# A change to a kernel

A Trainium2 kernel in raw Bass. Each change is traced through the code before it is run; then its result is given, and at the end why.

## The inputs

From the reference program:

~~~python
D_MODEL = 1024
BATCH = 1
SEQ = 256
DEPTH = 2
N_META = 16
N_A = DEPTH // 2
N_B = DEPTH - N_A
N_HEADS = 8
HEAD_DIM = D_MODEL // N_HEADS
D_FF = 2816
CONV_WIDTH = 3
BLOCK = 128
PAD = (-N_META) % BLOCK
LN_EPS = 1e-5
DEEPNORM_ALPHA = (2 * DEPTH) ** 0.25
DEEPNORM_BETA = (8 * DEPTH) ** -0.25
NEG_INF = -1e30
DEPTH_2 = 1
PAD_2 = BLOCK - N_META
EPS = 1e-6
NEG = -1e30
SSD_INNER = 2 * D_MODEL
SSD_HEADDIM = 64
SSD_HEADS = SSD_INNER // SSD_HEADDIM
SSD_GROUPS = 4
SSD_HPG = SSD_HEADS // SSD_GROUPS
SSD_STATE = 128
SSD_CONV = 4
SSD_XBC = SSD_INNER + 2 * SSD_GROUPS * SSD_STATE
ATT_HEADS = 16
ATT_KV_HEADS = 2
ATT_HEADDIM = 64
ATT_GQ = ATT_HEADS // ATT_KV_HEADS
WINDOW = 128
ATT_Q = ATT_HEADS * ATT_HEADDIM
ATT_KV = ATT_KV_HEADS * ATT_HEADDIM
REL_BUCKETS = 32
REL_MAX_DIST = 128
FFN_CONV = 3
N_BRANCH = 2
IN_WIDTHS = (SSD_INNER, SSD_XBC, SSD_HEADS, ATT_Q, ATT_KV, ATT_KV, D_MODEL, D_MODEL)
_drawn_inputs = setup_inputs
def setup_inputs(seed=0):
    out = dict(first_inputs(seed))
    for name, value in second_inputs(seed + 1).items():
        if name != "x":
            out[name + "_2"] = value
    return out
def setup_inputs(seed=0):
    import zlib
    import numpy as np
    out = dict(_drawn_inputs(seed))
    spreads = {}
    factors = {'ssd_conv_b_2': 7.92, 'attn_sinks_2': 8.0, 'gate_b_2': 2.719, 'ffn_conv_b_2': 8.0}
    for name, (base, spread) in spreads.items():
        noise = np.random.default_rng([zlib.crc32(name.encode()), seed]).standard_normal(out[name].shape)
        drawn = base * np.exp(spread * noise) if base else spread * noise
        out[name] = __import__('jax').numpy.asarray(drawn.astype(out[name].dtype))
    for name, factor in factors.items():
        out[name] = (out[name] * factor).astype(out[name].dtype)
    return out
~~~

## The kernel

This version passes the check below. Parts that the changes do not touch are left out, as marked.

~~~python
import math
from contextlib import ExitStack
import numpy as np
import concourse.bass as bass
from concourse import mybir
from concourse.alu_op_type import AluOpType as ALU
F32 = mybir.dt.float32
F32R = mybir.dt.float32r
ACT = mybir.ActivationFunctionType
AX = mybir.AxisListType
T = 272
NMETA = 16
D = 1024
KD = 8
FF = 2816
KF = 22
ALPHA = 4 ** 0.25
QT = ((0, 16), (16, 144), (144, 272))
ST = ((0, 128), (128, 256), (256, 272))
TS = 14
NV = T - TS
NEG = -1e30
STRIP = 384
MSTRIP = 288
# ... lines 25 to 31 left out
    def bucket(dist):
        d = np.maximum(dist, 0)
        big = 16 + (np.log(np.maximum(d, 16).astype(np.float32) / np.float32(16))
                    / np.float32(math.log(128 / 16)) * np.float32(16)).astype(np.int32)
        return np.where(d < 16, d, np.minimum(big, 31))
# ... lines 37 to 43 left out
PENDING = "freed by a side step that is still to come"
class Queue:
    def __init__(self, sem):
        self.items, self.sem, self.n = [], sem, 0
    def wait(self, *tickets):
        for t in tickets:
            if t is None:
                continue
            if isinstance(t, list):
                self.wait(*t)
            else:
                self.items.append(("wait", t[0], t[1]))
    def quiet(self, fn, *after):
        self.wait(*after)
        self.items.append(("run", fn, None, 0))
    def do(self, fn, *after):
        self.wait(*after)
        self.n += 1
        self.items.append(("run", fn, self.sem, 1))
        return (self.sem, self.n)
    def dma(self, fn, sem, *after):
        self.wait(*after)
        self.items.append(("run", fn, sem, 16))
    def place(self):
        inner = Queue(None)
        self.items.append(("place", inner))
        return inner
# ... lines 71 to 83 left out
def program(nc, A, out, scratch):
    ctx = ExitStack()
    with ctx:
        build(nc, A, out, scratch, ctx)
def build(nc, A, out, scratch, ctx):
    uid = [0]
    def sb(stack, shape, dt=F32):
        uid[0] += 1
        return stack.enter_context(nc.sbuf_tensor(f"t{uid[0]}", shape, dt))
    def sem(name):
        return ctx.enter_context(nc.semaphore(name))
    PE, AC, DV, GP, SP = (Queue(sem(f"s_{n}")) for n in ("pe", "act", "dve", "pool", "sp"))
    NR, NH, LA = 4, 3, 2
# ... lines 97 to 99 left out
    H = sb(ctx, [128, KD, T])
    XH = sb(ctx, [128, KD, T], F32R)
    XL = sb(ctx, [128, KD, T], F32R)
    PV = sb(ctx, [128, 4, 128])
# ... lines 104 to 109 left out
    RS = sb(ctx, [128, T])
    LNV = sb(ctx, [128, T])
    cc = sb(ctx, [128, 4])
    PS = [ctx.enter_context(nc.psum_tensor(f"ps{i}", [128, 512], F32)) for i in range(8)]
# ... lines 114 to 116 left out
    WF, FB, RB = sb(b1, [128, KD, 8]), sb(b1, [8, 1]), sb(b1, [32, 16])
    cstk = ExitStack()
    XC = sb(b1, [128, KD, T])
# ... lines 120 to 126 left out
    s_raw = [sem(f"s_raw{i}") for i in range(NR)]
    GP.wait((s_raw[0], 16))
    GP.dma(lambda e: e.dma_start(cm[:], A["c_cm"]), s_c)
    GP.dma(lambda e: e.dma_start(tri[:], A["c_tri"]), s_c)
    rows = [
        [("ln_gain", "l a (c p) -> (l a c) p"), ("ln_bias", "l a (c p) -> (l a c) p"),
# ... lines 133 to 141 left out
    for t, parts in enumerate(rows):
        for name, how in parts:
# ... lines 144 to 148 left out
            r0, n = nrow[t], v.shape[0]
            GP.dma(lambda e, t=t, r0=r0, n=n, v=v: e.dma_start(prow[r0:r0 + n, t, :], v), s_p)
            col[key] = (t, r0)
            nrow[t] += n
            n_p += 16
    def pc(key, i):
        t, r0 = col[key]
        return PV[:, t, r0 + i:r0 + i + 1]
    s_f, s_b = sem("s_f"), sem("s_b")
    GP.dma(lambda e: e.dma_start(WF[:], A["kv_w"][:, 2048:2056].rearrange("(k p) c -> p k c", p=128)), s_f)
    GP.dma(lambda e: e.dma_start(FB[:], A["f_bias"].rearrange("(p a) -> p a", a=1)), s_f)
    GP.dma(lambda e: e.dma_start(RB[:], A["rel_bias_2"]), s_f)
    m_c = DV.do(lambda e: e.memset(mean1[:], 1.0 / 1024))
    DV.do(lambda e: e.memset(mean5[:], 1.0 / 512))
# ... lines 163 to 201 left out
    def run_side(n):
        while n > 0 and side:
            side.pop(0)()
            n -= 1
    pair, ring, credit = [0], [(0, 2)], [0.0]
    cur = [0]
    def gemm(src, nk, c0, nch, xs, n0, n1, evac):
        pair[0] = (pair[0] + 1) % len(ring[0])
        b0 = cur[0] = ring[0][pair[0]]
        N = n1 - n0
# ... lines 212 to 214 left out
        for kg in range(0, nk, 8):
            g = min(8, nk - kg)
            n, hi, lo, ready = unit(src[kg * 128:(kg + g) * 128, c0:c0 + 128 * nch], g, 128 * nch)
            spots = [(AC.place(), DV.place())]
            if kg == 0:
# ... lines 220 to 250 left out
    def advance(share):
        if not side:
            credit[0] = 0.0
            return
        credit[0] += rate[0] * share / 24
        while credit[0] >= 1:
            credit[0] -= 1
            run_side(1)
    def drain():
        run_side(len(side) + 1000)
    def split(src, hi, lo, *after):
        a = AC.do(lambda e: e.activation(hi, src, ACT.Copy), *after)
        d = DV.do(lambda e: e.tensor_tensor(lo, src, hi.bitcast(F32), ALU.subtract), a, *after)
        return [a, d]
    def ptr(o, i, rows):
        return lambda e: e.transpose(o, i, ident[0:rows, 0:rows])
    def copy_act(o, i, scale=1.0):
        return lambda e: e.activation(o, i, ACT.Copy, scale=scale)
    def fn_act(o, i, f, **kw):
        return lambda e: e.activation(o, i, f, **kw)
    def tt(o, a, b, op):
        return lambda e: e.tensor_tensor(o, a, b, op)
    def stt(o, a, s, b, op0, op1):
        return lambda e: e.scalar_tensor_tensor(out=o, in0=a, scalar=s, in1=b, op0=op0, op1=op1)
    def ts(o, a, s1, s2, op0, op1=None):
        if op1 is None:
            return lambda e: e.tensor_scalar(o, a, s1, None, op0)
        return lambda e: e.tensor_scalar(o, a, s1, s2, op0, op1)
    def mm(o, a, b, st=True, sp=True):
        return lambda e: e.matmul(o, a, b, start=st, stop=sp)
    def now():
        return [(q.sem, q.n) for q in (PE, AC, DV, GP) if q.n]
    xs = []
    h_t = [None] * KD
# ... lines 285 to 296 left out
    def params(t):
        n = nrow[t]
        k = PE.do(ptr(PS[6][:, 0:n], prow[0:n, t, :], n), (s_p, n_p), bank[6])
        bank[6] = AC.do(copy_act(PV[:, t, 0:n], PS[6][:, 0:n]), k)
        p_t.append(bank[6])
        prow_done.append(k)
    for t in range(4):
        side.append(lambda t=t: params(t))
    fence = now()
    cstk.close()
    R = sb(b1, [128, KD, T])
    SQ = sb(b1, [128, 4, T])
    KXH = sb(b1, [128, KD, T], F32R)
    KXL = sb(b1, [128, KD, T], F32R)
    r_free = [list(fence) + [prow_done]]
    acc_t, last_t = [None], [None]
    def residual(j, n0):
        def evac(ps, tk):
            free = []
            for m in range(2):
                k = 2 * j + m
                t = DV.do(stt(R[:, k, n0:T], H[:, k, n0:T], ALPHA, ps[m], ALU.mult, ALU.add),
                          tk[m], h_t[k], r_free[0])
                free.append(t)
# ... lines 321 to 330 left out
    def rstd(psum, tk, eps, n):
        a = AC.do(fn_act(LNV[:, 0:n], psum, ACT.Ln, bias=cc[:, eps:eps + 1]), tk, m_c)
        return a, AC.do(fn_act(RS[:, 0:n], LNV[:, 0:n], ACT.Exp, scale=-0.5), a)
    def layer_norm(i, hi, lo, n0=0, spread=False):
        drain()
        res, d, a1, c_t, t = [], [None] * KD, [None] * KD, [None] * 4, {}
        mean, var = PS[7][:, n0:T], PS[6][:, n0:T]
        def means():
            AC.do(fn_act(cc[:, 3:4], cc[:, 2:3], ACT.Ln), m_c)
            PE.quiet(mm(mean, mean1[:], LNV[:, n0:T], True, False), acc_t[0], bank[7])
            PE.quiet(mm(mean, mean1[:], R[:, 6, n0:T], False, False), last_t[0][0])
            t["mean"] = PE.do(mm(mean, mean1[:], R[:, 7, n0:T], False, True), last_t[0][1])
        def centre(j):
            s = slice(2 * j, 2 * j + 2)
            m = mean.unsqueeze(1).to_broadcast([128, 2, T - n0])
            c_t[j] = DV.do(tt(XC[:, s, n0:T], R[:, s, n0:T], m, ALU.subtract), t["mean"], r_free[0])
            q = slice(2 * (j % 2), 2 * (j % 2) + 2)
            t["sq", j] = AC.do(fn_act(SQ[:, q, n0:T], XC[:, s, n0:T], ACT.Square), c_t[j], t.get(("var", j - 2)))
            bank[7] = c_t[j]
        def variance(j):
            for k in (2 * j, 2 * j + 1):
                f = mm(var, mean1[:], SQ[:, k % 4, n0:T], k == 0, k == KD - 1)
                t["var", j] = PE.do(f, t["sq", j], bank[6] if k == 0 else None)
        def root():
            bank[6], t["r"] = rstd(var, t["var", 3], 0, T - n0)
        def scale(k):
            d[k] = DV.do(tt(XC[:, k, n0:T], XC[:, k, n0:T], RS[:, 0:T - n0], ALU.mult), t["r"], c_t[k // 2])
        def high(k):
            g, b = pc("ln_gain", 8 * i + k), pc("ln_bias", 8 * i + k)
            a1[k] = AC.do(fn_act(hi[:, k, n0:T], XC[:, k, n0:T], ACT.Identity, scale=g, bias=b), d[k], p_t)
        def whole(k):
            g, b = pc("ln_gain", 8 * i + k), pc("ln_bias", 8 * i + k)
            h_t[k] = AC.do(fn_act(H[:, k, n0:T], XC[:, k, n0:T], ACT.Identity, scale=g, bias=b), d[k])
            if hi is not None:
                l = DV.do(tt(lo[:, k, n0:T], H[:, k, n0:T], hi[:, k, n0:T].bitcast(F32), ALU.subtract), h_t[k])
                res.append((hi[:, k, :], lo[:, k, :], a1[k], l))
            if k == KD - 1:
                r_free[0] = [c_t[-1], t["var", 3], h_t[k], l if hi is not None else None]
# ... lines 369 to 377 left out
            drain()
        return res
    def ffn(wg, wu, wd, xs, n0=0):
        with ExitStack() as st:
            fence = now()
            HH, HL = sb(st, [128, KF, T], F32R), sb(st, [128, KF, T], F32R)
            SG = [sb(st, [128, 2, T]) for _ in range(2)]
            hid = []
            sg_t, hp_free = [None, None], [fence, fence]
            ring[0] = (0, 2, 4)
            for j in range(11):
                s = j % 2
                def evac_g(ps, tk):
                    sg_t[s] = [AC.do(fn_act(SG[s][:, m, n0:T], ps[m], ACT.Silu), tk[m], hp_free[s]) for m in range(2)]
                    return sg_t[s]
                def evac_u(ps, tk):
                    free = [DV.do(stt(SG[s][:, m, n0:T], SG[s][:, m, n0:T], 0.5, ps[m], ALU.mult, ALU.mult),
                                  tk[m], sg_t[s][m]) for m in range(2)]
                    hs = [split(SG[s][:, m, n0:T], HH[:, 2 * j + m, n0:T], HL[:, 2 * j + m, n0:T], free[m], fence)
                          for m in range(2)]
                    hp_free[s] = hs[0] + hs[1]
                    hid.extend((HH[:, 2 * j + m, :], HL[:, 2 * j + m, :], *hs[m]) for m in range(2))
                    return free
                gemm(wg, KD, 256 * j, 2, xs, n0, T, evac_g)
                gemm(wu, KD, 256 * j, 2, xs, n0, T, evac_u)
            drain()
            for j in range(4):
                gemm(wd, KF, 256 * j, 2, hid, n0, T, residual(j, n0))
            ring[0] = (0, 2)
    def short_conv(xs):
        with ExitStack() as st:
            fence = now()
            CH, CL = sb(st, [128, KD, T], F32R), sb(st, [128, KD, T], F32R)
            CT = [sb(st, [128, 2, T]) for _ in range(2)]
            Y = [sb(st, [128, 2, T]) for _ in range(2)]
            w_in = A["conv_w_in"][0]
            res = []
            u_free, y_free = [fence, fence], [fence, fence]
            ct, yt = [None], [None]
            for j in range(4):
                s = j % 2
                def evac_c(ps, tk):
                    ct[0] = [AC.do(copy_act(CT[s][:, m, :], ps[m]), tk[m], u_free[s]) for m in range(2)]
                    return ct[0]
                def evac_v(ps, tk):
                    u = [DV.do(tt(CT[s][:, m, :], CT[s][:, m, :], ps[m], ALU.mult), tk[m], ct[0][m]) for m in range(2)]
                    y = [DV.do(ts(Y[s][:, m, :], CT[s][:, m, :], pc("conv_w", 16 + 2 * j + m), None, ALU.mult),
                               u[m], p_t, y_free[s]) for m in range(2)]
                    for o in (1, 2):
                        y = [DV.do(stt(Y[s][:, m, o:T], CT[s][:, m, 0:T - o], pc("conv_w", 8 * (2 - o) + 2 * j + m),
                                       Y[s][:, m, o:T], ALU.mult, ALU.add), y[m]) for m in range(2)]
                    u_free[s] = y
                    yt[0] = y
                    return u
                def evac_b(ps, tk):
                    free = [DV.do(tt(Y[s][:, m, :], Y[s][:, m, :], ps[m], ALU.mult), tk[m], yt[0][m]) for m in range(2)]
                    hs = [split(Y[s][:, m, :], CH[:, 2 * j + m, :], CL[:, 2 * j + m, :], free[m], fence)
                          for m in range(2)]
                    y_free[s] = hs[0] + hs[1]
                    res.extend((CH[:, 2 * j + m, :], CL[:, 2 * j + m, :], *hs[m]) for m in range(2))
                    return free
                gemm(w_in, KD, 1024 + 256 * j, 2, xs, 0, T, evac_c)
                gemm(w_in, KD, 2048 + 256 * j, 2, xs, 0, T, evac_v)
                gemm(w_in, KD, 256 * j, 2, xs, 0, T, evac_b)
            for j in range(4):
                gemm(A["conv_w_out"][0], KD, 256 * j, 2, res, 0, T, residual(j, 0))
    ffn(A["ffn1_wg"][0], A["ffn1_wu"][0], A["ffn1_wd"][0], xs)
    xs = layer_norm(0, XH, XL)
    short_conv(xs)
    xs = layer_norm(1, XH, XL)
    ffn(A["ffn2_wg"][0], A["ffn2_wu"][0], A["ffn2_wd"][0], xs)
    kxs = layer_norm(2, KXH, KXL)
    fg = ExitStack()
    NCF = sb(fg, [128, T])
    NCH, NCL = sb(fg, [128, T], F32R), sb(fg, [128, T], F32R)
    CTT = sb(fg, [128, 3, 8])
    xf = XC[:, :, :].rearrange("p a c -> p (a c)")
    rf = R[:, :, :].rearrange("p a c -> p (a c)")
    CB = [xf[:, 0:528], xf[:, 528:1056]]
    Z8, L8 = xf[0:8, 1056:1328], xf[0:8, 1328:1600]
    XM, SMK = rf[0:16, 0:1024], rf[0:16, 1024:1024 + STRIP + MSTRIP]
    HOT = SQ[0:32, :, :].rearrange("p a c -> p (a c)")[:, 0:STRIP + MSTRIP]
    s_nc = []
    v = {}
    fence = now()
    GP.dma(lambda e: e.dma_start(XM, A["meta_tokens_2"]), s_b, fence)
    GP.dma(lambda e: e.dma_start(HOT, A["c_hot"]), s_b)
    GP.dma(lambda e: e.dma_start(SMK, A["c_smask"]), s_b)
    v["zero"] = [DV.do(lambda e, b=b: e.memset(b, 0.0), fence) for b in CB]
    def logits(k):
        v["t"] = PE.do(mm(PS[6][0:8, 0:T], WF[:, k, :], H[:, k, :], k == 0, k == KD - 1),
                       (s_f, 48), h_t[k], bank[6] if k == 0 else None)
    def logits_out():
        v["z"] = v["t"] = AC.do(fn_act(Z8, PS[6][0:8, 0:T], ACT.Identity, bias=FB[:, 0:1]), v["t"])
        bank[6] = v["z"]
    def softplus_steps(z, n, tmp, v):
        def s1():
            v["t"] = AC.do(fn_act(tmp, z, ACT.Abs), v["t"])
        def s2():
            v["t"] = AC.do(fn_act(tmp, tmp, ACT.Exp, scale=-1.0), v["t"])
        def s3():
            v["t"] = AC.do(fn_act(tmp, tmp, ACT.Ln, bias=cc[0:n, 2:3]), v["t"], m_c)
        return [s1, s2, s3]
    def log_gate():
        v["t"] = DV.do(stt(CB[0][0:8, 256:256 + T], Z8, 0.0, L8, ALU.min, ALU.subtract), v["t"], v["zero"])
    def cumsum_steps(bufs, n, v):
        def add(i, s):
            a, b = bufs[i], bufs[1 - i]
            v["t"] = DV.do(tt(b[0:n, 256:256 + T], a[0:n, 256:256 + T], a[0:n, 256 - s:256 - s + T], ALU.add), v["t"])
        return [lambda i=i: add(i % 2, 1 << i) for i in range(9)]
    C = CB[1][:, 256:256 + T]
    def gates_out():
        v["a"] = AC.do(fn_act(NCF[:], C, ACT.Copy, scale=-1.0), v["t"])
    def gates_split():
        s_nc.extend(split(NCF[:], NCH[:], NCL[:], v["a"]))
    def gates_T():
        for i, (q0, q1) in list(enumerate(QT))[1:]:
            k = PE.do(ptr(PS[6][0:q1 - q0, 8 * i:8 * i + 8], C[0:8, q0:q1], 8), v["t"], bank[6])
        bank[6] = AC.do(copy_act(CTT[:, 1:3, :], PS[6][:, 8:24].rearrange("p (a c) -> p a c", a=2)), k)
        s_nc.append(bank[6])
    def meta2():
        for k in range(KD):
            t = PE.do(ptr(PS[6][:, 16 * k:16 * k + 16], XM[:, k * 128:(k + 1) * 128], 16), (s_b, 48), bank[6])
        t = DV.do(lambda e: e.tensor_copy(H[:, :, 0:16], PS[6][:, 0:128].rearrange("p (k t) -> p k t", k=KD)),
                  t, v["z"])
        bank[6] = t
        h_t[:] = [[x, t] for x in h_t]
        r_free[0] = r_free[0] + [t] + s_nc
    WS = STRIP + MSTRIP
    sv = scratch
    def strips():
        k = PE.do(mm(PS[6][0:16, 0:STRIP], RB[:], HOT[:, 0:STRIP]), (s_b, 48), (s_f, 48), bank[6])
        k2 = PE.do(mm(PS[7][0:16, 0:MSTRIP], RB[:], HOT[:, STRIP:]), bank[7])
        d = DV.do(tt(SMK[:, 0:STRIP], SMK[:, 0:STRIP], PS[6][0:16, 0:STRIP], ALU.add), k)
        d2 = DV.do(tt(SMK[:, STRIP:], SMK[:, STRIP:], PS[7][0:16, 0:MSTRIP], ALU.add), k2)
        bank[6], bank[7] = d, d2
        GP.dma(lambda e: e.dma_start(sv.rearrange("q h j -> h q j"),
                                     SMK.unsqueeze(1).to_broadcast([16, 128, WS])), s_b, d, d2)
        r_free[0] = r_free[0] + [(s_b, 64)]
    side += [lambda k=k: logits(k) for k in range(KD)] + [logits_out]
    side += softplus_steps(Z8, 8, L8, v) + [log_gate] + cumsum_steps(CB, 8, v)
    side += [gates_out, gates_split, gates_T, meta2, strips]
    ffn(A["ffn1_wg"][1], A["ffn1_wu"][1], A["ffn1_wd"][1], kxs, NMETA)
    xs = layer_norm(3, XH, XL, NMETA, spread=True)
    def zero_pad(bufs, fence):
        return [DV.do(lambda e, b=b: e.memset(b[:], 0.0), fence) for b in bufs]
    class Softmax:
        def __init__(self, st, fence, tiles):
            self.tiles = tiles
            self.SS = [sb(st, [128, 432]) for _ in range(2)]
            self.P = [sb(st, [128, 432]) for _ in range(3)]
            self.PT0 = [sb(st, [128, T]) for _ in range(1)]
            self.PT1 = [sb(st, [128, 256]) for _ in range(1)]
            self.PT2 = [sb(st, [128, 128]) for _ in range(1)]
            self.MX = [sb(st, [128, 3]) for _ in range(2)]
            self.NM = [sb(st, [128, 3]) for _ in range(2)]
            self.SM = [sb(st, [128, 3]) for _ in range(2)]
            self.RC = [sb(st, [128, 3]) for _ in range(2)]
            self.init = zero_pad(self.MX + self.SM + self.PT0, fence)
            self.fence = fence
            self.p_free, self.s_free, self.pt_free = [None] * 3, [None] * 2, None
            self.p_t, self.ex_t = [None] * 3, [None] * 2
        COLS = ((416, 432), (272, 416), (0, 272))
        def reduce_exp(self, h, s_t, sink=None):
            i, P = h % 2, self.P[h % 3]
            SS, MX, NM, SM = (x[i] for x in (self.SS, self.MX, self.NM, self.SM))
            mx = []
            for q in self.tiles:
                c0, c1 = self.COLS[q]
                n = 16 if q == 0 else 128
                mx.append(DV.do(lambda e, c0=c0, c1=c1, n=n, q=q: e.tensor_reduce(
                    MX[0:n, q:q + 1], SS[0:n, c0:c1], AX.X, ALU.max), s_t[q], self.init))
            if sink is None:
                nm = DV.do(ts(NM[:], MX[:], -1.0, None, ALU.mult), mx)
            else:
                nm = DV.do(ts(NM[:], MX[:], sink, -1.0, ALU.max, ALU.mult), mx)
            ex = []
            for q in self.tiles:
                c0, c1 = self.COLS[q]
                n = 16 if q == 0 else 128
                ex.append(AC.do(fn_act(P[0:n, c0:c1], SS[0:n, c0:c1], ACT.Exp, bias=NM[0:n, q:q + 1],
                                       accum_out=SM[0:n, q:q + 1]), nm, self.p_free[h % 3], self.fence))
            self.s_free[i] = ex
            es = None
            if sink is not None:
                es = AC.do(fn_act(MX[:], NM[:], ACT.Exp, bias=sink), nm)
            self.ex_t[i] = ex, es
        def normalise(self, h):
            i, P = h % 2, self.P[h % 3]
            MX, SM, RC = (x[i] for x in (self.MX, self.SM, self.RC))
            ex, es = self.ex_t[i]
            if es is not None:
                ex = [DV.do(tt(SM[:], SM[:], MX[:], ALU.add), es, ex)]
            rc = [DV.do(lambda e: e.reciprocal(RC[:, 1:3], SM[:, 1:3]), ex)]
            if 0 in self.tiles:
                rc.append(DV.do(lambda e: e.reciprocal(RC[0:16, 0:1], SM[0:16, 0:1])))
            pt = []
            for q in self.tiles:
                c0, c1 = self.COLS[q]
                n = 16 if q == 0 else 128
                pt.append(DV.do(ts(P[0:n, c0:c1], P[0:n, c0:c1], RC[0:n, q:q + 1], None, ALU.mult), rc))
            self.p_t[h % 3] = pt
        def transposes(self, h):
            P = self.P[h % 3]
            PE.wait(self.p_t[h % 3], bank[6])
            t0 = 16
            if 0 in self.tiles:
                t0 = 0
                PE.quiet(ptr(PS[6][0:16, 0:16], P[0:16, 416:432], 16))
            PE.quiet(ptr(PS[6][0:16, 16:144], P[:, 272:288], 128))
            PE.quiet(ptr(PS[6][0:16, 144:272], P[:, 0:16], 128))
            k6 = PE.do(ptr(PS[6][:, 272:400], P[:, 144:272], 128))
            a0 = AC.do(copy_act(self.PT0[0][0:16, t0:272], PS[6][0:16, t0:272]), k6, self.pt_free, self.init)
            a2 = AC.do(copy_act(self.PT2[0][:], PS[6][:, 272:400]), k6)
            bank[6] = a2
            return [a0, a2]
        def transposes2(self, h):
            P = self.P[h % 3]
            PE.quiet(ptr(PS[7][:, 0:128], P[:, 288:416], 128), bank[7])
            k7 = PE.do(ptr(PS[7][:, 128:256], P[:, 16:144], 128))
            self.p_free[h % 3] = k7
            a1 = DV.do(lambda e: e.tensor_copy(self.PT1[0][:], PS[7][:, 0:256]), k7, self.pt_free, self.fence)
            bank[7] = a1
            return [a1]
    def pipeline(h, a, n, b, b2, re, c, heads=8):
        r = []
        for step, x in ((a, h), (n, h - 1), (c, h - 3), (re, h), (b, h - 2), (b2, h - 2)):
            if 0 <= x < heads:
                r.append(lambda step=step, x=x: step(x))
        return r
    with ExitStack() as st:
        fence = now()
        OH, OL = sb(st, [128, KD, T], F32R), sb(st, [128, KD, T], F32R)
        QF, KF_, VF = ([sb(st, [128, 2, T]) for _ in range(2)] for _ in range(3))
        VM = [sb(st, [128, 3, 128]) for _ in range(4)]
        sm = Softmax(st, fence, (2, 1))
        vm_init = zero_pad(VM, fence)
        heads = {}
        ores = [None] * 8
        qkv_free = [fence, fence]
        def step_a(h):
            p, m, i = (h // 2) % 2, h % 2, h % 2
            q, k, v = QF[p][:, m, :], KF_[p][:, m, :], VF[p][:, m, :]
            inq = heads[h // 2]
            e_r = identR[:, h:h + 1].to_broadcast([128, 128])
            PE.wait(inq, bank[4], s_nc, t_idr)
            PE.quiet(mm(PS[4][:, 0:T], q[:, 144:272], k, True, False))
            PE.quiet(mm(PS[4][:, 0:T], e_r, NCH[:, :], False, False))
            k4 = PE.do(mm(PS[4][:, 0:T], e_r, NCL[:, :], False, True))
            PE.wait(bank[5])
            PE.quiet(mm(PS[5][:, 0:144], q[:, 16:144], k[:, 0:144], True, False))
            PE.quiet(mm(PS[5][:, 0:144], e_r, NCH[:, 0:144], False, False))
            k5 = PE.do(mm(PS[5][:, 0:144], e_r, NCL[:, 0:144], False, True))
            s2 = DV.do(stt(sm.SS[i][:, 0:272], PS[4][:, 0:T], CTT[:, 2, h:h + 1], cm[:], ALU.add, ALU.add),
                       k4, sm.s_free[i], fence, (s_c, 32))
            s1 = DV.do(stt(sm.SS[i][:, 272:416], PS[5][:, 0:144], CTT[:, 1, h:h + 1], cm[:, 128:272],
                           ALU.add, ALU.add), k5)
            bank[4], bank[5] = s2, s1
            PE.wait(bank[6])
            for t, (k0, k1) in enumerate(QT):
                kv = PE.do(ptr(PS[6][0:k1 - k0, 128 * t:128 * t + 128], v[:, k0:k1], 128))
            vf = heads.get(("vm", h - 4))
            a = AC.do(copy_act(VM[h % 4][0:16, 0, :], PS[6][0:16, 0:128]), kv, vf, vm_init)
            b = AC.do(copy_act(VM[h % 4][:, 1:3, :], PS[6][:, 128:384].rearrange("p (t c) -> p t c", t=2)), kv, vf)
            bank[6] = b
            heads[("v", h)] = [a, b]
            if m == 1:
                qkv_free[p] = [kv]
            heads[("s", h)] = [None, s1, s2]
        def step_re(h):
            sm.reduce_exp(h, heads[("s", h)])
        def step_b(h):
            heads[("pt", h)] = sm.transposes(h)
        def step_b2(h):
            heads[("pt", h)] += sm.transposes2(h)
        def step_c(h):
            i = h % 2
            PE.wait(heads[("pt", h)], heads[("v", h)], bank[7])
            PE.quiet(mm(PS[7][:, 16:T], VM[h % 4][:, 0, :], sm.PT0[0][:, 16:T], True, False))
            PE.quiet(mm(PS[7][:, 16:T], VM[h % 4][:, 1, :], sm.PT1[0][:], False, False))
            t = PE.do(mm(PS[7][:, 144:T], VM[h % 4][:, 2, :], sm.PT2[0][:], False, True))
            sm.pt_free = t
            heads[("vm", h)] = t
            s = split(PS[7][:, 16:T], OH[:, h, 16:T], OL[:, h, 16:T], t, fence)
            bank[7] = s
            ores[h] = (OH[:, h, :], OL[:, h, :], *s)
        def take(dst, p, scale, key, n0):
            def evac(ps, tk):
                t = [AC.do(copy_act(dst[p][:, m, n0:T], ps[m], scale), tk[m], qkv_free[p]) for m in range(2)]
                heads[key] = heads.get(key, []) + t
                return t
            return evac
        def kv(j):
            gemm(A["kv_w"], KD, 256 * j, 2, kxs, 0, T, take(KF_, j % 2, 1.0, j, 0))
            gemm(A["kv_w"], KD, 1024 + 256 * j, 2, kxs, 0, T, take(VF, j % 2, 1.0, j, 0))
        rate[0] = 24
        kv(0)
        drain()
        rate[0] = 6
        for j in range(4):
            p = j % 2
            if j:
                kv(j)
            gemm(A["attn_w_q"][0], KD, 256 * j, 2, xs, NMETA, T, take(QF, p, 1.0 / math.sqrt(128), j, NMETA))
            if j:
                drain()
            side.extend(x for h in (2 * j, 2 * j + 1) for x in pipeline(h, step_a, sm.normalise, step_b, step_b2, step_re, step_c))
        side.extend(pipeline(8, step_a, sm.normalise, step_b, step_b2, step_re, step_c))
        side.extend(pipeline(9, step_a, sm.normalise, step_b, step_b2, step_re, step_c))
        side.extend(pipeline(10, step_a, sm.normalise, step_b, step_b2, step_re, step_c))
        drain()
        rate[0] = 2
        for j in range(4):
            gemm(A["attn_w_o"][0], KD, 256 * j, 2, ores, NMETA, T, residual(j, NMETA))
    xs = layer_norm(4, XH, XL, NMETA)
    fg.close()
    ffn(A["ffn2_wg"][1], A["ffn2_wu"][1], A["ffn2_wd"][1], xs, NMETA)
    layer_norm(5, None, None, NMETA)
    fence = now()
    b1.close()
    b2 = ExitStack()
    u_stk = ExitStack()
    SQ2 = sb(u_stk, [128, 4, T])
    UT = sb(u_stk, [128, KD, T])
    def rms_norm(key, n0, fence, emit):
        n = T - n0
        var_t, free = None, [fence, fence]
        for j in range(4):
            q = slice(2 * (j % 2), 2 * (j % 2) + 2)
            a = AC.do(fn_act(SQ2[:, q, 0:n], H[:, 2 * j:2 * j + 2, n0:T], ACT.Square),
                      h_t[2 * j], h_t[2 * j + 1], free[j % 2])
            for k in (2 * j, 2 * j + 1):
                f = mm(PS[6][:, 0:n], mean1[:], SQ2[:, k % 4, 0:n], k == 0, k == KD - 1)
                var_t = PE.do(f, a, bank[6] if k == 0 else None)
            free[j % 2] = var_t
        a, r = rstd(PS[6][:, 0:n], var_t, 1, n)
        bank[6] = a
        d = []
        for k in range(KD):
            d.append(DV.do(tt(UT[:, k, 0:n], H[:, k, n0:T], RS[:, 0:n], ALU.mult), r, h_t[k], fence))
        emit([UT[:, k, 0:n] for k in range(KD)], d, [pc(key, k) for k in range(KD)])
    def normed(key, n0, fence):
        res = []
        def emit(u, d, w):
            hi = [XH[:, k, n0:T] for k in range(KD)]
            a = [AC.do(fn_act(hi[k], u[k], ACT.Copy, scale=w[k]), d[k], p_t) for k in range(KD)]
            for k in range(KD):
                l = DV.do(stt(XL[:, k, n0:T], u[k], w[k], hi[k].bitcast(F32), ALU.mult, ALU.subtract), a[k])
                res.append((XH[:, k, :], XL[:, k, :], a[k], l))
        rms_norm(key, n0, fence, emit)
        return res
    us = normed("norm_mix_w_2", 0, fence)
    W_IN = A["w_in_2"][0]
    u_stk.close()
    Z0, X_0, DT0, Q0, K0, GS0, GA0 = 0, 2048, 5120, 5152, 6176, 6432, 7456
    ma = ExitStack()
    GA = sb(ma, [128, KD, NV])
    ZS = sb(ma, [128, 16, NV])
    fence0 = now()
    with ExitStack() as st:
        fence = now()
        AH, AL = sb(st, [128, KD, NV], F32R), sb(st, [128, KD, NV], F32R)
        SNK = sb(st, [128, 16])
        B2 = sb(st, [128, 16, 272])
        B1 = sb(st, [128, 16, 16])
        B0 = sb(st, [16, 16, 16])
        QR = [sb(st, [128, T]) for _ in range(8)]
        KZ = [[sb(st, [128, T]) for _ in range(2)] for _ in range(2)]
        VV = sb(st, [128, T])
        VM = sb(st, [128, 3, 128])
        sm = Softmax(st, fence, (2, 1, 0))
        sk = A["attn_sinks_2"]
        GP.dma(lambda e: e.dma_start(SNK[:], bass.AP(tensor=sk.tensor, offset=sk.offset, ap=[[0, 128], [1, 16]])),
               s_b, fence)
        PT_ = 16 * WS
        def shifted(off, nq, n):
            return bass.AP(tensor=sv.tensor, offset=sv.offset + off, ap=[[PT_ - 1, nq], [WS, 16], [1, n]])
        GP.dma(lambda e: e.dma_start(B2[:, :, 16:272], shifted(127, 128, 256)), s_b, (s_b, 64))
        GP.dma(lambda e: e.dma_start(B2[:, :, 0:16], shifted(STRIP + 271 - 144, 128, 16)), s_b)
        GP.dma(lambda e: e.dma_start(B1[:], shifted(STRIP + 271 - 16, 128, 16)), s_b)
        GP.dma(lambda e: e.dma_start(B0[:], shifted(STRIP + 271, 16, 16)), s_b)
        bias_in = (s_b, 64 + 80)
        kz_init = zero_pad([KZ[0][0], KZ[0][1], KZ[1][0], KZ[1][1], VM], fence)
        q_t = [None] * 8
        kv_t = []
        ares = [None] * 8
        def evac_q(j):
            def evac(ps, tk):
                t = [AC.do(copy_act(QR[2 * j + m][:], ps[m], 0.125), tk[m], fence) for m in range(2)]
                q_t[2 * j], q_t[2 * j + 1] = t
                return t
            return evac
        def evac_kv(ps, tk):
            for g in range(2):
                for par in range(2):
                    o = KZ[par][g][64 * par:64 * par + 64, :]
                    kv_t.append(AC.do(copy_act(o, ps[0][64 * g:64 * g + 64, :]), tk[0], kz_init))
            v = DV.do(lambda e: e.tensor_copy(VV[:], ps[1]), tk[1], fence)
            def vt():
                PE.wait(v, bank[6])
                for t, (k0, k1) in enumerate(QT):
                    k = PE.do(ptr(PS[6][0:k1 - k0, 128 * t:128 * t + 128], VV[:, k0:k1], 128))
                a = AC.do(copy_act(VM[0:16, 0, :], PS[6][0:16, 0:128]), k, kz_init)
                b = AC.do(copy_act(VM[:, 1:3, :], PS[6][:, 128:384].rearrange("p (t c) -> p t c", t=2)), k)
                bank[6] = b
                kv_t.extend([a, b])
            side.append(vt)
            return [kv_t[3], v]
        pts = {}
        def swa_a(h):
            c, par, g, i = h // 2, h % 2, h // 8, h % 2
            q, kz = QR[c], KZ[par][g]
            PE.wait(q_t[c], kv_t, bank[4])
            k4 = PE.do(mm(PS[4][:, 0:T], q[:, 144:272], kz[:]))
            PE.wait(bank[5])
            PE.quiet(mm(PS[5][:, 0:144], q[:, 16:144], kz[:, 0:144]))
            k5 = PE.do(mm(PS[5][0:16, 144:160], q[:, 0:16], kz[:, 0:16]))
            SS = sm.SS[i]
            s2 = DV.do(tt(SS[:, 0:272], PS[4][:, 0:T], B2[:, h, :], ALU.add), k4, bias_in, sm.s_free[i], fence)
            DV.do(tt(SS[:, 272:288], PS[5][:, 0:16], B1[:, h, :], ALU.add), k5)
            s1 = DV.do(tt(SS[:, 288:416], PS[5][:, 16:144], B2[:, h, 144:272], ALU.add))
            s0 = DV.do(tt(SS[0:16, 416:432], PS[5][0:16, 144:160], B0[:, h, :], ALU.add))
            bank[4], bank[5] = s2, s0
            pts[("s", h)] = [s0, s1, s2]
        def swa_re(h):
            sm.reduce_exp(h, pts[("s", h)], SNK[:, h:h + 1])
        def swa_b(h):
            pts[h] = sm.transposes(h)
        def swa_b2(h):
            pts[h] += sm.transposes2(h)
        def swa_c(h):
# ... lines 809 to 812 left out
            PE.quiet(mm(oo[:, 0:T], VM[:, 0, gs], sm.PT0[0][:], True, False))
            PE.quiet(mm(oo[:, 16:T], VM[:, 1, gs], sm.PT1[0][:], False, False))
            t = PE.do(mm(oo[:, 144:T], VM[:, 2, gs], sm.PT2[0][:], False, True))
            sm.pt_free = t
            pp = slice(64 * par, 64 * par + 64)
            s = split(oo[:, TS:T], AH[pp, c, :], AL[pp, c, :], t, fence)
# ... lines 819 to 823 left out
        def keep(dst, j, *after):
            def evac(ps, tk):
                return [AC.do(copy_act(dst[:, 2 * j + m, :], ps[m]), tk[m], *after) for m in range(2)]
            return evac
        gemm(W_IN, KD, K0, 2, us, 0, T, evac_kv)
# ... lines 829 to 845 left out
        def silu_z(k):
            z_t[k] = AC.do(fn_act(ZS[:, k, :], ZS[:, k, :], ACT.Silu), last)
        side += [lambda k=k: silu_z(k) for k in range(16)]
        rate[0] = 6
        def evac_ya(j):
            def evac(ps, tk):
                t = [DV.do(tt(GA[:, 2 * j + m, :], GA[:, 2 * j + m, :], ps[m], ALU.mult), tk[m], g_t[2 * j + m])
                     for m in range(2)]
                ga_t[2 * j:2 * j + 2] = t
                return t
            return evac
# ... lines 857 to 859 left out
    Y = None
    ys = ExitStack()
    fence = now()
    YB = sb(ys, [128, 16, NV])
    y_t = [None] * 16
    with ExitStack() as st:
        BC = sb(st, [128, 8, T])
        CBM = sb(st, [128, 4, 432])
        ZD = sb(st, [32, T])
        LD = sb(st, [32, T])
        DTB, AL_, DC, DC2 = sb(st, [32, 1]), sb(st, [32, 1]), sb(st, [128, 16]), sb(st, [128, 32])
        CSB = [sb(st, [128, 256 + T]) for _ in range(2)]
        CSH, CSL = sb(st, [128, T], F32R), sb(st, [128, T], F32R)
        DTT, NCT = sb(st, [128, 3, 32]), sb(st, [128, 3, 32])
        CY = [sb(st, [128, 2, T]) for _ in range(2)]
        XDT = [sb(st, [128, 3, 128]) for _ in range(2)]
        EX = [sb(st, [128, 432]) for _ in range(4)]
        s_d = sem("s_d")
        GP.dma(lambda e: e.dma_start(DTB[:], A["ssd_dt_bias_2"].rearrange("l p -> p l")), s_d, fence)
        GP.dma(lambda e: e.dma_start(AL_[:], A["ssd_a_log_2"].rearrange("l p -> p l")), s_d)
        dd = A["ssd_d_2"]
        GP.dma(lambda e: e.dma_start(
            DC2[:], bass.AP(tensor=dd.tensor, offset=dd.offset, ap=[[0, 128], [1, 32]])), s_d)
        d_in = (s_d, 48)
        dc_t = [AC.do(copy_act(DC[64 * a:64 * a + 64, :],
                               DC2[64 * a:64 * a + 64, :].rearrange("p (c a) -> p c a", a=2)[:, :, a]), d_in, fence)
                for a in range(2)]
# ... lines 887 to 889 left out
        def neg_a():
            a = AC.do(fn_act(AL_[:], AL_[:], ACT.Exp), d_in)
            w["a"] = DV.do(ts(AL_[:], AL_[:], -1.0, None, ALU.mult), a)
        def dt_done():
            w["dt"] = w["t"] = DV.do(stt(ZD[:], ZD[:], 0.0, LD[:], ALU.max, ALU.add), w["t"])
        def log_decay():
            w["t"] = DV.do(ts(CSB[0][0:32, 256:256 + T], ZD[:], AL_[:, 0:1], None, ALU.mult),
                           w["t"], w["a"], cs_zero)
        C = CSB[1][:, 256:256 + T]
        def decay_split():
            w["s"] = split(C, CSH[:], CSL[:], w["t"])
        def decay_T():
            PE.wait(bank[6], w["dt"], w["t"])
            for i, (t0, t1) in enumerate(ST):
                PE.quiet(ptr(PS[6][0:t1 - t0, 32 * i:32 * i + 32], ZD[:, t0:t1], 32))
                k = PE.do(ptr(PS[6][0:t1 - t0, 96 + 32 * i:128 + 32 * i], C[0:32, t0:t1], 32))
            r = []
            for o, dst, sc in ((0, DTT, 1.0), (96, NCT, -1.0)):
                r.append(AC.do(copy_act(dst[:, 0:2, :], PS[6][:, o:o + 64].rearrange("p (a c) -> p a c", a=2),
                                        sc), k, fence))
                r.append(AC.do(copy_act(dst[0:16, 2, :], PS[6][0:16, o + 64:o + 96], sc), k))
            bank[6] = r[-1]
            dt["t"] = r + w["s"]
        def evac_dt(ps, tk):
            z = w["t"] = AC.do(fn_act(ZD[:], ps[0][0:32, :], ACT.Identity, bias=DTB[:, 0:1]), tk[0], d_in, fence)
            side.extend(softplus_steps(ZD[:], 32, LD[:], w) + [dt_done, neg_a, log_decay]
                        + cumsum_steps(CSB, 32, w) + [decay_split, decay_T])
            return [z]
        def conv(ps, tk, c, dst, free):
            p = [pc("ssd_conv_w_2", 24 * 3 + c + m) for m in range(2)]
            y = [AC.do(fn_act(dst[m], ps[m], ACT.Copy, scale=p[m]), tk[m], p_t, free) for m in range(2)]
            for o in (1, 2, 3):
                y = [DV.do(stt(dst[m][:, o:T], ps[m][:, 0:T - o], pc("ssd_conv_w_2", 24 * (3 - o) + c + m),
                               dst[m][:, o:T], ALU.mult, ALU.add), y[m]) for m in range(2)]
            z = [AC.do(fn_act(dst[m], dst[m], ACT.Silu, bias=pc("ssd_conv_b_2", c + m)), y[m]) for m in range(2)]
            return y, z
# ... lines 926 to 929 left out
            def evac_bc(ps, tk):
                y, z = conv(ps, tk, 16 + 2 * j, [BC[:, 2 * j + m, :] for m in range(2)], fence)
                bc_t[2 * j:2 * j + 2] = z
                return y
            gemm(W_IN, KD, X_0 + 2048 + 256 * j, 2, us, 0, T, evac_bc)
        cb_t = [None] * 4
        def cb(g):
            b = 4 + g % 2
            B, C = BC[:, g, :], BC[:, 4 + g, :]
            PE.wait(bc_t[g], bc_t[4 + g], bank[b], bank[7])
            PE.quiet(mm(PS[b][:, 0:272], B[:, 0:128], C[:, :]))
            k1 = PE.do(mm(PS[b][:, 272:416], B[:, 128:256], C[:, 128:272]))
            k2 = PE.do(mm(PS[7][0:16, 0:16], B[:, 256:272], C[:, 256:272]))
            d = DV.do(tt(CBM[:, g, 0:416], PS[b][:, 0:416], tri[:, 0:416], ALU.mult), k1, fence, (s_c, 32))
            d2 = DV.do(tt(CBM[0:16, g, 416:432], PS[7][0:16, 0:16], tri[0:16, 416:432], ALU.mult), k2)
            bank[b], bank[7] = d, d2
            cb_t[g] = [d, d2]
# ... lines 947 to 951 left out
        def ssd_x(c):
# ... lines 953 to 958 left out
            src = PS[6][:, 0:256].rearrange("p (t h d) -> p t h d", t=2, h=2)
            d = DV.do(tt(o, src, DTT[:, 0:2, 2 * c:2 * c + 2].unsqueeze(3).to_broadcast([128, 2, 2, 64]), ALU.mult),
                      k, dt["t"], xdt_free[p])
            o2 = XDT[p][0:16, 2, :].rearrange("p (h d) -> p h d", h=2)
            s2 = PS[6][0:16, 256:384].rearrange("p (h d) -> p h d", h=2)
            d2 = DV.do(tt(o2, s2, DTT[0:16, 2, 2 * c:2 * c + 2].unsqueeze(2).to_broadcast([16, 2, 64]), ALU.mult), k)
            bank[6] = d2
            xd_t[c] = [d, d2]
        def ssd_e(h):
# ... lines 968 to 972 left out
            E = EX[i]
            DV.do(ts(E[:, 0:272], PS[b][:, 0:T], NCT[:, 0, h:h + 1], 0.0, ALU.add, ALU.min),
                  k, dt["t"], m_free[i], fence)
            c1 = DV.do(ts(E[:, 272:416], PS[b][:, 128:T], NCT[:, 1, h:h + 1], 0.0, ALU.add, ALU.min))
            c2 = DV.do(ts(E[0:16, 416:432], PS[b][0:16, 256:T], NCT[0:16, 2, h:h + 1], 0.0, ALU.add, ALU.min))
            bank[b] = c2
            e_t[h] = [AC.do(fn_act(E[:, 0:416], E[:, 0:416], ACT.Exp), c1),
                      AC.do(fn_act(E[0:16, 416:432], E[0:16, 416:432], ACT.Exp), c2)]
        def ssd_m(h):
            E, g = EX[h % 4], h // 8
            m_t[h] = [GP.do(tt(E[:, 0:416], E[:, 0:416], CBM[:, g, 0:416], ALU.mult), e_t[h], cb_t[g]),
                      GP.do(tt(E[0:16, 416:432], E[0:16, 416:432], CBM[0:16, g, 416:432], ALU.mult))]
        def ssd_y(c):
            p = c % 2
            PE.wait(bank[7], xd_t[c])
            for par in range(2):
                h = 2 * c + par
                M = EX[h % 4]
# ... lines 991 to 998 left out
            x = CY[(c // 2) % 2][:, c % 2, TS:T]
            d = DV.do(stt(YB[:, c, :], x, DC[:, c:c + 1], PS[7][:, TS:T], ALU.mult, ALU.add), k, dc_t, fence)
            bank[7] = d
            xs_free[(c // 2) % 2] = [d]
            y_t[c] = GP.do(tt(YB[:, c, :], YB[:, c, :], ZS[:, c, :], ALU.mult), d, z_t[c])
        drain()
        rate[0] = 12
        for j in range(8):
            def evac_xs(ps, tk):
                s = j % 2
                y, z = conv(ps, tk, 2 * j, [CY[s][:, m, :] for m in range(2)], xs_free[s])
                xs_t[2 * j], xs_t[2 * j + 1] = z
                return y
# ... lines 1012 to 1021 left out
        fence = now()
    fin = ExitStack()
    YH, YL = sb(fin, [128, 16, NV], F32R), sb(fin, [128, 16, NV], F32R)
    SY = sb(fin, [128, 4, NV])
    GS = sb(fin, [128, KD, NV])
# ... lines 1027 to 1029 left out
    def gn_sum(g):
        s = slice(4 * g, 4 * g + 4)
        a = AC.do(fn_act(SY[:], YB[:, s, :], ACT.Square), y_t[4 * g:4 * g + 4], fence, gn.get("sy"))
        PE.wait(a, bank[6])
        for k in range(4):
            t = PE.do(mm(PS[6][:, 0:NV], mean5[:], SY[:, k, :], k == 0, k == 3))
        gn["sy"] = t
        gn[g] = t
    def gn_rstd(g):
        s = slice(4 * g, 4 * g + 4)
        a, r = rstd(PS[6][:, 0:NV], gn[g], 1, NV)
        bank[6] = a
        rb = RS[:, 0:NV].unsqueeze(1).to_broadcast([128, 4, NV])
        gn[g] = DV.do(tt(YB[:, s, :], YB[:, s, :], rb, ALU.mult), r)
    def gn_out(k):
        w = pc("ssd_norm_w_2", k)
        a = AC.do(fn_act(YH[:, k, :], YB[:, k, :], ACT.Copy, scale=w), gn[k // 4])
        l = DV.do(stt(YL[:, k, :], YB[:, k, :], w, YH[:, k, :].bitcast(F32), ALU.mult, ALU.subtract), a)
        yres.append((YH[:, k, :], YL[:, k, :], a, l))
    for g in range(4):
        side.append(lambda g=g: gn_sum(g))
        side.append(lambda g=g: gn_rstd(g))
# ... lines 1052 to 1055 left out
    for j in range(4):
        def evac_gs(ps, tk):
            t = [AC.do(copy_act(GS[:, 2 * j + m, :], ps[m]), tk[m], fence) for m in range(2)]
            gs_t[2 * j:2 * j + 2] = t
            return t
# ... lines 1061 to 1067 left out
    for j in range(4):
        def evac_ys(ps, tk):
            t = [DV.do(tt(GS[:, 2 * j + m, :], GS[:, 2 * j + m, :], ps[m], ALU.mult), tk[m], gs_t[2 * j + m])
                 for m in range(2)]
            for m in range(2):
                k = 2 * j + m
                d = DV.do(tt(GS[:, k, :], GS[:, k, :], GA[:, k, :], ALU.add), t[m], ga_t[k])
                s = split(GS[:, k, :], XH[:, k, TS:T], XL[:, k, TS:T], d, x_free)
                mres.append((XH[:, k, :], XL[:, k, :], *s))
            return t
        gemm(A["w_ssd_branch_2"][0], 16, 256 * j, 2, yres, 0, NV, evac_ys)
    def add_h(j, n0):
        def evac(ps, tk):
            t = [DV.do(tt(H[:, 2 * j + m, n0:T], H[:, 2 * j + m, n0:T], ps[m], ALU.add), tk[m], h_t[2 * j + m])
                 for m in range(2)]
            h_t[2 * j:2 * j + 2] = t
            return t
        return evac
    for j in range(4):
        gemm(A["w_out_2"][0], KD, 256 * j, 2, mres, TS, T, add_h(j, TS))
    fence = now()
# ... lines 1089 to 1092 left out
    UT = sb(b2, [128, KD, T])
    us = normed("norm_ffn_w_2", TS, fence)
    NO = T - NMETA
    with ExitStack() as st:
        HH, HL = sb(st, [128, KF, NO], F32R), sb(st, [128, KF, NO], F32R)
        UP = [sb(st, [128, 2, NO]) for _ in range(2)]
        GT = [sb(st, [128, 2, NO]) for _ in range(2)]
# ... lines 1100 to 1102 left out
        def fw(tap, c):
            return pc("fw01", 44 * tap + c) if tap < 2 else pc("fw2", c)
        def conv3(ps, tk, c, dst, free):
            y = [AC.do(fn_act(dst[:, m, :], ps[m][:, 2:2 + NO], ACT.Identity, scale=fw(2, c + m),
                              bias=pc("ffn_conv_b_2", c + m)), tk[m], free) for m in range(2)]
            for o in (1, 0):
                y = [DV.do(stt(dst[:, m, :], ps[m][:, o:o + NO], fw(o, c + m), dst[:, m, :], ALU.mult, ALU.add),
                           y[m]) for m in range(2)]
            return y
        for j in range(11):
            s = j % 2
            def evac_g(ps, tk):
                y = conv3(ps, tk, 22 + 2 * j, GT[s], free[s])
                up_t[0] = [AC.do(fn_act(GT[s][:, m, :], GT[s][:, m, :], ACT.Silu), y[m]) for m in range(2)]
                return y
            def evac_u(ps, tk):
                y = conv3(ps, tk, 2 * j, UP[s], free[s])
                d = [DV.do(tt(UP[s][:, m, :], UP[s][:, m, :], GT[s][:, m, :], ALU.mult), y[m], up_t[0][m])
                     for m in range(2)]
                hs = [split(UP[s][:, m, :], HH[:, 2 * j + m, :], HL[:, 2 * j + m, :], d[m], fence) for m in range(2)]
                free[s] = hs[0] + hs[1]
                hid.extend((HH[:, 2 * j + m, :], HL[:, 2 * j + m, :], *hs[m]) for m in range(2))
                return y
# ... lines 1126 to 1129 left out
        fence = now()
    OT = sb(b2, [128, 2, D])
    FN = sb(b2, [128, 4, NO])
# ... lines 1133 to 1135 left out
    def emit(u, d, w):
        for k in range(KD):
            i, b = k % 4, 4 + k % 2
            a = AC.do(fn_act(FN[:, i, :], u[k], ACT.Copy, scale=w[k]), d[k], fn_free[i])
            PE.wait(a, bank[b])
            PE.quiet(ptr(PS[b][:, 0:128], FN[:, i, 0:128], 128))
            fn_free[i] = t = PE.do(ptr(PS[b][:, 128:256], FN[:, i, 128:256], 128))
            o = DV.do(lambda e, k=k, b=b: e.tensor_copy(OT[:, :, k * 128:k * 128 + 128],
                                                        PS[b][:, 0:256].rearrange("p (t c) -> p t c", t=2)), t, fence)
            bank[b] = o
            o_t.append(o)
# ... lines 1147 to 1155 left out
    def _(e):
        SP.run(e)
    @block.gpsimd
    def _(e):
        GP.run(e)
    @block.scalar
    def _(e):
        AC.run(e)
    @block.vector
    def _(e):
        DV.run(e)
    @block.tensor
    def _(e):
        PE.run(e)
def kernel(**inputs):
# ... lines 1171 to 1176 left out
    A = {n[3:]: nc.dram_tensor(n, a.shape, mybir.dt.from_np(a.dtype), kind="ExternalInput").ap()
         for n, a in arrays.items()}
    out = nc.dram_tensor("out_y", (1, 256, 1024), F32, kind="ExternalOutput").ap()
    scratch = nc.dram_tensor("strips", (128, 16, STRIP + MSTRIP), F32, kind="Internal").ap()
# ... lines 1181 to 1184 left out
~~~

## The check

Each version is built for the chip and then run in the instruction-level simulator with its race detector on. The run must end, and the outputs must be finite and agree with the reference within bounds. A version can fail by a data race, a semaphore race, a deadlock, NaN or inf, wrong values, a read of memory that it has not written, or a refusal by the build. The simulator fills memory that was never written with NaN and refuses most reads of bytes that still belong to an earlier tile.

## Change 1, to the kernel above

~~~diff
--- before.py
+++ after.py
@@ -575,7 +575,7 @@
             for q in self.tiles:
                 c0, c1 = self.COLS[q]
                 n = 16 if q == 0 else 128
-                pt.append(DV.do(ts(P[0:n, c0:c1], P[0:n, c0:c1], RC[0:n, q:q + 1], None, ALU.mult), rc))
+                pt.append(GP.do(ts(P[0:n, c0:c1], P[0:n, c0:c1], RC[0:n, q:q + 1], None, ALU.mult), rc))
             self.p_t[h % 3] = pt
         def transposes(self, h):
             P = self.P[h % 3]
@@ -596,7 +596,7 @@
             PE.quiet(ptr(PS[7][:, 0:128], P[:, 288:416], 128), bank[7])
             k7 = PE.do(ptr(PS[7][:, 128:256], P[:, 16:144], 128))
             self.p_free[h % 3] = k7
-            a1 = DV.do(lambda e: e.tensor_copy(self.PT1[0][:], PS[7][:, 0:256]), k7, self.pt_free, self.fence)
+            a1 = AC.do(copy_act(self.PT1[0][:], PS[7][:, 0:256]), k7, self.pt_free, self.fence)
             bank[7] = a1
             return [a1]
     def pipeline(h, a, n, b, b2, re, c, heads=8):
~~~

### Trace

1. The diff, hunk by hunk.
- Hunk 1, `Softmax.normalise`: the in-place scaling `P[0:n, c0:c1] * RC[0:n, q:q + 1]` moves from `DV.do` to `GP.do`. It touches SBUF `P[h % 3]` and `RC[h % 2]`. The tickets `p_t` now count on `s_pool`, and `s_dve` loses 2 or 3 increments per head.
- Hunk 2, `transposes2`: the copy `PS[7][:, 0:256]` to `PT1[0]` moves from a vector `tensor_copy` to `AC.do(copy_act(...))`. The ticket `a1` and `bank[7]` now count on `s_act`.

2. Are the operands legal? In hunk 1, `P` and `RC` come from `sb` and are fp32 SBUF. The Trainium skill, "PSUM — Partial Sum Buffer", bars GpSimd from PSUM and lets ScalarE read it. Hunk 1 names no PSUM operand, and hunk 2 is a ScalarE fp32 read. On `tensor_scalar` with a pointer scalar on GpSimd, the Trainium skill does not say.

3. Do the counts shift? `do` runs `self.n += 1` and returns `(self.sem, self.n)`, so tickets renumber themselves. The fixed counts `(s_b, 64)` and `(s_c, 32)` are DMA semaphores, which the diff leaves alone.

4. Pipeline order. `pipeline(h)` gives a(h), n(h-1), c(h-3), re(h), b(h-2), b2(h-2).
- h=1: a1, n0, re1.
- h=2: a2, n1, re2, b0, b2(0).
- h=3: a3, n2, c0, re3, b1, b2(1).
- h=8: n7, c5, b6, b2(6).

5. `P`, forward edges. The GpSimd op waits `rc`. `rc[0]` waits `ex`, the Exp writes of `P`, or the vector add that waits `es, ex`. The PE transposes run behind `PE.wait(self.p_t[h % 3], bank[6])`, which holds every Pool ticket. Exp(h+3) rewrites the slot only after `p_free[h % 3] = k7`, and `k7` follows that wait on the PE queue. `P` is closed on all sides.

6. `RC`, write after read. Slot i = h % 2 is written by `reciprocal(RC[:, 1:3], SM[:, 1:3])` in n(h) and again in n(h+2). Before the change, reader and rewriter both sat on the vector queue. Now Pool reads `RC[0]` in n0, and vector rewrites `RC[0]` in n2. Is n2's reciprocal ordered after n0's Pool ops? Its only wait is `ex`, from re2.
- Exp(2) waits `nm`, `p_free[2]` and `fence`. `p_free[2]` is still `None`, because b2(2) is the first to set it, in pipeline(4).
- `nm`(2) waits `mx`, which waits the scores of a2.
- The vector ops of a2 and a3 precede the reciprocal. a3's `s2` waits `k4`(3), a PE ticket.
- PE order: a2 matmuls, then b0 with its wait on `p_t[0]`, b2(0), then a3 matmuls.
- So `k4`(3) is issued behind the wait for n0's Pool tickets. `s2`(3) waits `k4`(3), and n2's reciprocal is queued after `s2`(3) on vector, whose queue is in order and blocks at that wait.

The edge exists for head 2. A middle trip, n4 against n2: b2's transposes in pipeline(4), then a5, then n4, the same chain.

7. The last trips have no a step, since `0 <= x < heads` drops a8. n6 sits in pipeline(7) behind a7, which follows b4: closed as in step 6. n7 in pipeline(8) rewrites `RC[1]`, last read by Pool in n5 (pipeline(6)). The wait on `p_t` of head 5 is in b5, pipeline(7): a7, n6, c4, re7, b5, b2(5).
- n7's reciprocal waits `ex`(7). Exp(7) waits `nm`(7) and `p_free[7 % 3 = 1]`, which is `k7` of head 4. That covers n4's Pool ops, not n5's.
- Vector work between b5 and n7: in the old code, b2(5)'s `tensor_copy` waited `k7`(5), which would have closed this edge. Hunk 2 moves that copy to ScalarE, queued after Exp(7).
- c4's `split` on vector waits a PE ticket issued before b5.
- For h=7, j=3, the steps are queued after the last q `gemm`, and `drain()` runs them with no gemm between. No evacuation adds a vector wait.

Nothing ties n7's write of `RC[1][:, 1:3]` to n5's Pool reads of `RC[1][:, 2:3]` and `[:, 1:2]`. This is an unordered cross-engine pair.

8. Hunk 2 otherwise. `a1` waits `k7` and `pt_free`. step_c waits `heads[("pt", h)]` and `bank[7]`. Bank 7's next PE write waits `a1`. The previous `split` reads are covered by `bank[7] = s` in b2's first transpose. This part holds.

9. Deadlock? Pool's queued `ts` ops wait only on earlier-traced vector tickets, and the DMA issues ahead of them wait on earlier tickets or, at the start, on the load that raises `s_raw[0]`. No cycle forms. The second attention's driver and `swa_c` are partly left out, and are not judged here.

10. Weighing. The missing edge at head 7 of the first attention is structural and present on every schedule. The only earlier possibility is a build refusal of the Pool op, and no printed rule supports one. The race detector should report the write-after-read on `RC[1]`.

Verdict before the run: it fails with a data race (chance of passing: 7 in 100).

### Result

The version failed with a data race.

~~~text
RaceCondition: Single-core race (core 0)
WRITE(t84) without proper synchronization with prior op READ(t84) which is Pool instruction #38, but this WRITE is only synchronized with Pool instructions through #37.
Prior Instruction I-613 :  PL TensorScalarPtr wait:S[s_dve]>=399 out=[dt.float32@t73_set:[[432, 128], [1, 272]]] in=[dt.float32@t73_set:[[432, 128], [1, 272]], dt.float32@t84_set+2:[[3, 128], [1, 1]]] op0=AluOpType.mult reverse0=False op1=AluOpType.bypass reverse1=False apply_transpose=False is_tensor_scalar_addr=False is_scalar_tensor_tensor=False is_tensor_tensor_scan=False negate_second_output=False  update:S[s_pool]++1
Current Instruction I-6068 : DVE Reciprocal wait:S[s_act]>=336 out=[dt.float32@t84_set+1:[[3, 128], [1, 2]]] in=[dt.float32@t82_set+1:[[3, 128], [1, 2]]]  update:S[s_dve]++1
Prior Instruction Traceback:
  File
~~~

## Trying a fix

Step 7 found this fault. The read is q=2 in n5, `P[2]` (`t73`) by `RC[1]` (`t84`); the write is n7's first `reciprocal`, from `SM[1]` (`t82`). Its `s_act` wait orders Pool only through #37, so it must also count head h-2's Pool tickets.

~~~diff
--- before.py
+++ after.py
@@ -569,5 +569,5 @@
             if es is not None:
                 ex = [DV.do(tt(SM[:], SM[:], MX[:], ALU.add), es, ex)]
-            rc = [DV.do(lambda e: e.reciprocal(RC[:, 1:3], SM[:, 1:3]), ex)]
+            rc = [DV.do(lambda e: e.reciprocal(RC[:, 1:3], SM[:, 1:3]), ex, self.p_t[(h + 1) % 3])]
             if 0 in self.tiles:
                 rc.append(DV.do(lambda e: e.reciprocal(RC[0:16, 0:1], SM[0:16, 0:1])))
~~~

`(h + 1) % 3` is the slot of head h-2, or `None` for the first two heads, and `wait` skips `None`. Both reciprocals follow the new wait on the vector queue, so `RC[i]` is closed in both attentions. The Pool tickets depend only on earlier vector work, so no cycle appears. The wait renumbers nothing. What remains is a second fault in left-out lines of the second attention, or a refusal there, which seems unlikely. Chance of passing: 90 in 100.

The patched version passed the check.

The run confirms that the one edge is enough for this check; the patched version was not run on a chip. The patch cures the fault and keeps both hunks. For heads 2 to 6 of the first attention the wait repeats an existing order; at head 7 vector now waits for Pool. The same wait on `nm` in `reduce_exp` would also supply the order (not run), since `nm` of a head stands before its reciprocal on the vector queue. The forecast on the second attention rests partly on its left-out driver.

## Why change 1 failed

The rule comes from the message: a write must be synchronized with the prior read by another engine. In the original kernel, reader and writer of `RC` were both vector instructions, and at head 7 b2(5)'s vector `tensor_copy`, which waited `k7`(5), stood between them.

On a chip (not run) the Trainium skill, "Trainium Architecture — The Big Picture", calls unsynchronized access by two engines a real hazard: a late Pool op would scale head 5 by head 7's reciprocals.

The trace in hindsight. Steps 6 and 7 decided it, and both hold on the deciding edge. The result settles the doubt of steps 2 and 10: the build accepts `tensor_scalar` with a pointer scalar on GpSimd. The patched version shows that both hunks can stay once the edge is supplied. Step 7's claim that no evacuation adds a vector wait leaned on the partly left-out `gemm`. Step 9 left the second attention unjudged, since its driver is left out; the patched version passed with it included.

To carry over. When the reader of a rotating buffer moves to another engine, find the wait that orders the next rewrite of that slot after it, and check the pipeline's last trips, where stages drop out. When a second edit moves an instruction off a queue, list the orderings its waits gave to the later instructions on that queue.
